# A change to a kernel

A Trainium2 kernel in raw Bass. Each change is traced through the code before it is run; then its result is given, and at the end why.

## The inputs

From the reference program:

~~~python
D_MODEL = 2048
BATCH = 1
SEQ = 256
DEPTH = 1
N_META = 16
D_FF = 5632
EPS = 1e-6
HG_HEADS = 12
HG_DK = 128
HG_DV = 128
HG_K = HG_HEADS * HG_DK
HG_WIDTH = HG_HEADS * HG_DV
HG_CHUNK = 64
S5_GROUP = 16
S5_GROUPS = 32
S5_WIDTH = S5_GROUP * S5_GROUPS
S5_STATE = 64
DT_MIN = 1e-3
DT_MAX = 1e-1
IN_COLS = 3 * HG_K + HG_WIDTH + S5_WIDTH + 2 * D_MODEL
kernel_name = "hybrid_hgrn2_s5_macaron_meta"
~~~

The reference program's inputs, by name, type and shape:

~~~text
x: float32 [1, 256, 2048]
meta_tokens: float32 [16, 2048]
norm_ffn1: float32 [1, 2048]
ffn1_w_gate: float32 [1, 2048, 5632]
ffn1_w_up: float32 [1, 2048, 5632]
ffn1_w_down: float32 [1, 5632, 2048]
norm_mix: float32 [1, 2048]
w_in: float32 [1, 2048, 10752]
hg_lower_bounds: float32 [2, 1536]
hg_norm: float32 [1, 1536]
hg_w_proj: float32 [1, 1536, 2048]
s5_lam_re: float32 [1, 32, 64]
s5_lam_im: float32 [1, 32, 64]
s5_log_step: float32 [1, 32]
s5_b_re: float32 [1, 32, 64, 16]
s5_b_im: float32 [1, 32, 64, 16]
s5_c_re: float32 [1, 32, 16, 64]
s5_c_im: float32 [1, 32, 16, 64]
s5_d: float32 [1, 32, 16]
s5_w_glu_a: float32 [1, 512, 2048]
s5_w_glu_b: float32 [1, 512, 2048]
w_out: float32 [1, 2048, 2048]
norm_ffn2: float32 [1, 2048]
ffn2_w_gate: float32 [1, 2048, 5632]
ffn2_w_up: float32 [1, 2048, 5632]
ffn2_w_down: float32 [1, 5632, 2048]
norm_final: float32 [2048]
~~~

## The kernel

This version passes the check below. Parts that the changes do not touch are left out, as marked.

~~~python
import concourse.bass as bass
from concourse import mybir
from contextlib import ExitStack
P = 128
D = 2048
DT = D // P
META, SEQ = 16, 256
T = META + SEQ
FF = 5632
HEADS, DK = 12, 128
HG = HEADS * DK
GROUPS, GP, STATE = 32, 16, 64
S5W = GROUPS * GP
UT = S5W // P
ST = GROUPS * STATE // P
SPU = ST // UT
EPS = 1e-6
LEVELS = 8
SLOTS = 6
KT, NC = 4, 256
RING = 4
LEAD = 3
FF_BLOCKS = FF // NC
HALVES = (12, 10)
HT = HALVES[0] * 2
HG_BLOCKS = HG // NC
U_BLOCK = 4 * HG_BLOCKS
GATE_BLOCK = U_BLOCK + S5W // NC
GATES = 2 * D // NC
GA = 6
GB = GATES - GA
PAIRED = HEADS - 1
FFN_QUADS = 2 * FF_BLOCKS + 2 * (FF // (KT * P))
Q_U = FFN_QUADS
Q_SCAN = Q_U + S5W // NC
Q_REST = Q_SCAN + ST
Q_HEADS = Q_REST + 3 * HG_BLOCKS - ST
Q_GLU = Q_HEADS + HG_BLOCKS + GATES
Q_PROJ = Q_GLU + 4 * (S5W // (KT * P))
Q_OUT = Q_PROJ + 2 * (HG // (KT * P))
Q_FFN2 = Q_OUT + 2 * (D // (KT * P))
UNITS = 4 * (Q_FFN2 + FFN_QUADS)
STORES = ((0, 1), (1, 2)) + tuple((k, k + 2) for k in range(2, DT, 2))
PASS_GLU, PASS_PROJ, PASS_OUT, PASS_FFN2 = 4, 8, 10, 12
PASSES_BEFORE = (0, PASS_GLU, PASS_FFN2, 16)
NORM_BANK = (7, 7, 7, 0)
M_HEADS = 20
M_GLU = M_HEADS + HG_BLOCKS + GATES
GLU_BANK = (0, 4, 0, 4) + 3 * (2, 6, 0, 4)
GLU_FREE = {v: 4 * PASS_GLU + (v - 2 if v < 4 else v - 4) + 1 for v in (2, 3, *range(6, 16))}
PROJ_FREE = tuple(4 * PASS_GLU + 12 + GLU_BANK[12:].index(2 * j) + 1 for j in range(4))
PI = 3.14159265358979
TWO_PI_PARTS = (6.28125, 0.0019340515136718750, 1.2556659146e-06)
INV_TWO_PI = 0.15915494309189535
ROUNDER = 12582912.0
GELU_A, GELU_B = 0.044715, 1.5957691216057308
class Tally:
    def __init__(self, engine, sem):
        self.engine, self.sem, self.base, self.n = engine, sem, 0, 0
    def __call__(self, ins):
        ins.then_inc(self.sem, 1)
        self.n += 1
    def join(self):
        self.engine.wait_ge(self.sem, self.base + self.n)
    def turn(self, i, per):
        self.start, self.per = self.n + (self.base if isinstance(self.base, int) else 0), per
        self.base, self.n = i * per + self.start, 0
    def done(self, times):
        assert self.n == self.per, (self.n, self.per)
        self.base, self.n = self.start + times * self.per, 0
def program(nc, hT, gains, ffn1, w_in, hg_lb, hg_norm, w_proj, s5v, s5b, s5c, s5d, w_glu, w_out, ffn2, outT):
    f32, f32r, i32 = mybir.dt.float32, mybir.dt.float32r, mybir.dt.int32
    bf16 = mybir.dt.bfloat16
    ALU, ACT, AX = mybir.AluOpType, mybir.ActivationFunctionType, mybir.AxisListType
    MUL, ADD, SUB = ALU.mult, ALU.add, ALU.subtract
    ds = bass.ds
    top = ExitStack()
    with top:
        def sem(name):
            return top.enter_context(nc.semaphore(name))
        def sb(name, shape, dt=f32):
            return top.enter_context(nc.sbuf_tensor(name, shape, dt))
# ... lines 83 to 89 left out
        ones = sb("ones", [P, P])
        ident = sb("ident", [P, P])
        scr = sb("scr", [P, 6, T])
        lb = sb("lb", [P, 2, HEADS])
        hgn = sb("hgn", [P, HEADS])
        dsk = sb("dsk", [P, UT])
        mag = sb("mag", [P, ST])
# ... lines 97 to 99 left out
        ps = top.enter_context(nc.psum_tensor("ps", [P, 8, 512], f32))
        def at(offset, name, shape, dt=f32):
            with ExitStack() as c:
                if offset:
                    c.enter_context(nc.sbuf_tensor("below_" + name, [P, offset], f32))
                return c.enter_context(nc.sbuf_tensor(name, shape, dt))
        TAB = 2 * HT * T + 2016
        hs = at(0, "hs", [P, HT, 2, T], f32r)
        h_hi, h_lo = hs[:, :, 0, :], hs[:, :, 1, :]
        sv = at(2 * HT * T, "sv", [P, 14, ST])
        lbt = at(2 * HT * T + 1760, "lbt", [P, 3, HEADS])
        bd = at(2 * HT * T + 224, "bd", [P, 2, ST, 2 * GP])
        btmp = at(2 * HT * T + 1248, "btmp", [P, ST * 32])
        bprod = at(2 * HT * T + 1760, "bprod", [P, ST, GP])
        e_re = at(TAB, "e_re", [P, ST, T])
        e_im = at(TAB + ST * T, "e_im", [P, ST, T])
        bt = at(TAB + 2 * ST * T, "bt", [P, UT, 2, P])
        cd = at(TAB + 2 * ST * T + 1024, "cd", [P, ST, 2, 2 * GP])
        QFV = 3 * HEADS * T
        qfv = at(0, "qfv", [P, 3 * HEADS, T])
        ys = at(QFV, "ys", [P, UT, SEQ])
        U5 = QFV + UT * SEQ
        u5 = at(U5, "u5", [P, UT, T])
        st_u = at(8 * T, "st_u", [P, 2, T], f32r)
        st_b = at(10 * T, "st_b", [P, 2, 2, P], f32r)
        st_c = at(U5 + UT * T + T + 256, "st_c", [P, SPU, 2, 2 * GP])
        sx = at(U5 + UT * T + T + 512, "sx", [P, SPU, 2, SEQ])
        inv = at(U5 + UT * T + T + 512 + SPU * 2 * SEQ, "inv", [P, T])
        assert U5 + UT * T + 2 * T + 512 + SPU * 2 * SEQ <= TAB
        gates_a = at(QFV, "gates_a", [P, 2 * GA, SEQ])
        zs = at(QFV + 3072, "zs", [P, UT, 2, SEQ], f32r)
        z_hi, z_lo = zs[:, :, 0, :], zs[:, :, 1, :]
        gout = at(QFV + 5120, "gout", [P, HEADS, SEQ])
        HD = QFV + 5120 + 3072
        qs = at(HD, "qs", [P, LEVELS + 1, SEQ])
        ks = at(HD + 2304, "ks", [P, LEVELS, T])
        fm = at(HD + 2304 + 2176, "fm", [P, 544])
        mask = at(HD + 5024, "mask", [P, SLOTS, P], bf16)
        dmask = at(HD + 5408, "dmask", [P, SLOTS, 32], bf16)
        prod = at(HD + 5536, "prod", [P, 2, SLOTS, 32])
        dia = at(HD + 5920, "dia", [P, 2, 32])
        sgs = at(HD + 6048, "sgs", [P, 2, SEQ])
        zg = at(U5, "zg", [P, UT, SEQ])
        att = at(HD + 6560, "att", [P, 3, P])
        att_m = at(HD + 6944, "att_m", [P, 2, P])
        v_tok = at(HD + 7200, "v_tok", [P, 2, P])
        v_meta = at(HD + 7456, "v_meta", [P, P])
        inv_seq = at(HD + 7584, "inv_seq", [P, SEQ])
        assert HD + 7584 + SEQ <= TAB + 2 * ST * T + 2048
        o_hi = at(0, "o_hi", [P, HEADS, T], f32r)
        o_lo = at(QFV + 5120, "o_lo", [P, HEADS, SEQ], f32r)
        gates_b = qfv[:, HEADS:3 * HEADS, 0:SEQ].rearrange("p (s b) t -> p s b t", s=2)
        y_a = at(HD, "y_a", [P, 8, SEQ])
        y_b = at(HD + 2048, "y_b", [P, 8, SEQ])
        ybuf = (y_a, y_b)
        raw_ready = [sem(f"raw_ready{j}") for j in range(RING)]
        hi_ready = sem("hi_ready")
        lo_ready = sem("lo_ready")
        unit_done = sem("unit_done")
        x_in = [sem(f"x_in{c}") for c in range(4)]
        x_first = [sem(f"x_first{c}") for c in range(2)]
        w_first = [sem(f"w_first{c}") for c in range(2)]
        first_hi = sem("first_hi")
        first_lo = sem("first_lo")
        ones_ready = sem("ones_ready")
# ... lines 165 to 210 left out
        head_in = sem("head_in")
        v_staged = sem("v_staged")
        levels = sem("levels")
        mask_ready = sem("mask_ready")
        scored = sem("scored")
        v_ready = sem("v_ready")
        att_ready = sem("att_ready")
        o_done = sem("o_done")
# ... lines 219 to 242 left out
            def load(j, w, group, col, u):
                if not isinstance(u, int) or u >= RING:
                    sp.wait_ge(lo_ready, u + 1)
                packed, across = w
                sp.dma_start(raw[:, j:j + 1, :, :].rearrange("p a t n -> p a (t n)"),
                             packed[ds(group * across + col, 1), :, :].rearrange("u p x -> p u x")).then_inc(raw_ready[j], 16)
            def column_block(w, col, q, before=None):
                for j in range(4):
                    if before:
                        before(j)
                    load(j, w, j, col, 4 * q + j)
            def passes(w, first_group, groups, q):
                for p in range(2):
                    with sp.Fori(0, groups) as g:
                        for j in range(4):
                            load(j, w, g + first_group, 4 * p + j, (g + q) * 4 + j)
                    q += groups
                return q
            def load_x(k0, k1, landed):
                sp.dma_start(h[:, k0:k1, :], hT[:, k0:k1, :]).then_inc(landed, 16)
            def load_first(w_gate, w_up):
                for c, (k0, k1) in enumerate(((0, 1), (1, 2), (2, 4))):
                    load_x(k0, k1, x_first[c] if c < 2 else x_in[0])
                    sp.dma_start(raw[:, 0, k0:k1, :], w_gate[0][0].rearrange("p (k n) -> p k n", n=NC)[:, k0:k1, :])\
                        .then_inc(w_first[c] if c < 2 else raw_ready[0], 16)
                for g in range(4):
                    if g:
                        load_x(4 * g, 4 * g + 4, x_in[g])
                        load(2 * g % RING, w_gate, g, 0, 2 * g)
                    load((2 * g + 1) % RING, w_up, g, 0, 2 * g + 1)
# ... lines 273 to 301 left out
            def columns(first, n, q):
                with sp.Fori(0, n) as b:
                    column_block(w_in, b + first, b + q)
# ... lines 305 to 325 left out
        def _(pe):
# ... lines 327 to 357 left out
            def keep_warm(n, bank):
                for _ in range(n):
                    pe.matmul(ps[:, bank, 0:P], ones[:, :], ones[:, :], start=True, stop=True)
            def halves_of(x):
                return x[:, 0, :], x[:, 1, :], x
            def rows(parts, first, c0, n):
                return lambda k: halves_of(parts[:, first + k, :, c0:c0 + n])
            def column_block(q, banks, c0, x_need, between=None, fresh=False, wide=False):
                for j in range(4):
                    by_tile = fresh and j == 0
                    if not by_tile:
                        pe.wait_ge(x_ready, x_need + 4 * j + 4)
                    unit(j, 4 * q + j, banks, T - c0, rows(xs, 4 * j, c0, T - c0), j == 0, j == 3,
                         x_need + 4 * j if by_tile else None, wide)
                    if between:
                        between(j)
# ... lines 374 to 381 left out
                        def rhs(k):
                            if parts is None:
                                kk = ds(g * 4 + k, 1)
                                return (o_hi[:, kk, 0:n].rearrange("p a t -> p (a t)"),
                                        o_lo[:, kk, :].rearrange("p a t -> p (a t)"), None)
                            if isinstance(g, int):
                                return halves_of(parts[:, 4 * g + k, :, c0:c0 + n])
                            return halves_of(parts[:, ds(g * 4 + k, 1), :, c0:c0 + n].rearrange("p a s t -> p (a s) t"))
# ... lines 390 to 423 left out
                    def first_blocks():
                        pe.wait_ge(gated, 1)
                        pe.wait_ge(hidden, 1)
                        for u in range(2 * RING):
                            g, s = u // 2, u % 2
                            unit(u % RING, u, 2 * s, T, rows(xs, 4 * g, 0, T), g == 0, g == 3, 4 * g)
                        column_block(2, 4, 0, 0, lambda j: norm(0, 0) if j == 0 else None)
                        pe.wait_ge(hidden, 2)
                        column_block(3, 2, 0, 0)
                    def block(b, mean=False):
                        pe.wait_ge(gated, b + done + 1)
                        column_block(b * 2 + q, 0, c0, f * 2 * DT, fresh=mean, wide=f == 1)
                        if mean:
                            norm(2 * f, c0)
                        pe.wait_ge(hidden, b + done + 1)
                        column_block(b * 2 + q + 1, 2, c0, f * 2 * DT, wide=f == 1)
# ... lines 440 to 446 left out
                        def free(j):
                            if j < 2:
                                pe.wait_ge((gated, hidden)[j], 1 + done + blocks)
# ... lines 450 to 462 left out
            for ut in range(UT):
                for r in range(2):
                    last = pe.transpose(ps[:, 4 + r, ut * P:(ut + 1) * P],
                                        bd[:, r, SPU * ut:SPU * (ut + 1), :].rearrange("p a b -> p (a b)"), ident[:, :])
            last.then_inc(bt_psum, 1)
            column_block(Q_U + 1, 2, 0, DT)
            def project_in(ut, pair):
                pe.wait_ge(bu_taken, ut * SPU + 2 * pair + 1)
                for r in range(2):
                    for a, b in ((0, 0), (0, 1), (1, 0)):
                        for t in range(2):
                            rows = slice(64 * pair + 32 * t, 64 * pair + 32 * t + 32)
                            last = pe.matmul(ps[:, 4 + 2 * t + r, 0:T], st_b[rows, a, r, :], st_u[rows, b, :],
                                             start=a + b == 0, stop=a == 1)
                last.then_inc(bu_done, 1)
            def project_out(ut):
                pe.wait_ge(scanned, ut * SPU + SPU)
                pe.wait_ge(block_out, ut * SPU + SPU + 2)
                pe.wait_ge(staged_c, ut + 1)
                for r in range(2):
                    for jj in range(SPU):
                        last = pe.matmul(ps[32 * jj:32 * jj + 32, 2, 0:SEQ], st_c[:, jj, r, :], sx[:, jj, r, :],
                                         start=r == 0, stop=r == 1)
                last.then_inc(cx_done, 1)
            def scan_blocks(ut, before):
                for jj in range(SPU):
                    pe.wait_ge(block_out, ut * SPU + jj + 1)
                    if jj == 1 and before is not None:
                        pe.wait_ge(ys_done, before + 2)
                    def between(j, jj=jj):
                        if j == 0 and jj == 0:
                            pe.wait_ge(staged, ut + 1)
                            project_in(ut, 0)
                        if j == 1 and jj == 0 and before is not None:
                            project_out(before)
                        if j == 2 and jj == 1:
                            project_in(ut, 1)
                    column_block(ut * SPU + Q_SCAN + jj, 2 * (jj % 2), 0 if jj else META, DT, between)
            scan_blocks(0, None)
            with pe.Fori(1, UT) as ut:
                scan_blocks(ut, ut - 1)
            pe.wait_ge(block_out, 17)
            column_block(Q_U + 18, 0, META, DT, lambda j: project_out(UT - 1) if j == 1 else None)
            pe.wait_ge(bu_taken, ST + 1)
            column_block(Q_U + 19, 4, META, DT)
            pe.wait_ge(ys_done, UT + 1)
            def score(hd):
                pe.wait_ge(levels, hd + 1)
                pe.wait_ge(v_staged, hd + 1)
                for b in range(2):
                    pe.transpose(ps[:, 2, b * P:(b + 1) * P], scr[:, 2, META + b * P:META + (b + 1) * P], ident[:, :])
                pe.transpose(ps[0:META, 2, 2 * P:3 * P], scr[:, 2, 0:META], ident[:, :])
                pe.matmul(ps[:, 3, 0:P], ks[:, 7, META:META + P], qs[:, 8, P:2 * P], start=True, stop=True)
                for b in range(2):
                    pe.matmul(ps[:, 3, (b + 1) * P:(b + 2) * P], ks[:, 4 + b, 0:P], qs[:, 8, b * P:(b + 1) * P],
                              start=True, stop=True)
                for l in (0, 2, 3, 4, 5):
                    for b in range(2):
                        for g in range(0, P, 32):
                            keys = ks[:, max(l - 1, 0), META + b * P + g:META + b * P + g + 32]
                            both = 2 if l == 0 else 1
                            pe.matmul(ps[g:g + 32, 6, (b * SLOTS + l) * 32:(b * SLOTS + l + both) * 32]
                                      .rearrange("p (l t) -> p l t", l=both), keys,
                                      qs[:, l:l + both, b * P + g:b * P + g + 32], start=True, stop=True)
                pe.wait_ge(ot_done, hd + 1)
                for b in range(2):
                    for l, t, n in ((6, 0, 32), (7, 32, 64), (6, 64, 32), (7, 0, 64)):
                        q0 = 64 if l == 7 else t + 32
                        last = pe.matmul(ps[t:t + 32, 7, SEQ + b * P + q0:SEQ + b * P + q0 + n],
                                         ks[:, l - 1, META + b * P + t:META + b * P + t + 32],
                                         qs[:, l, b * P + q0:b * P + q0 + n], start=True, stop=True)
                last.then_inc(scored, 1)
            def mix(hd):
                pe.wait_ge(att_ready, hd + 1)
                pe.wait_ge(v_ready, hd + 1)
                pe.matmul(ps[:, 2, 0:P], att[:, 0, :], v_tok[:, 0, :], start=True, stop=False)
                pe.matmul(ps[:, 2, 0:P], att_m[:, 0, :], v_meta[:, :], start=False, stop=True)
                pe.matmul(ps[:, 2, P:2 * P], att[:, 1, :], v_tok[:, 1, :], start=True, stop=False)
                pe.matmul(ps[:, 2, P:2 * P], att[:, 2, :], v_tok[:, 0, :], start=False, stop=False)
                pe.matmul(ps[:, 2, P:2 * P], att_m[:, 1, :], v_meta[:, :], start=False, stop=True).then_inc(o_done, 1)
            def back(hd):
                pe.wait_ge(on_ready, hd + 1)
                for b in range(2):
                    last = pe.transpose(ps[:, 7, b * P:(b + 1) * P], scr[:, 4, b * P:(b + 1) * P], ident[:, :])
                last.then_inc(ot_psum, 1)
            def head(hd):
                score(hd)
                pe.wait_ge(block_out, hd * 2 + M_HEADS - 1)
                column_block(hd * 2 + Q_HEADS, 0, META, DT, lambda j: mix(hd) if j == 2 else None)
                pe.wait_ge(block_out, hd * 2 + M_HEADS)
                column_block(hd * 2 + Q_HEADS + 1, 4, META, DT, lambda j: back(hd) if j == 0 else None)
            def glu(v):
                if v in GLU_FREE:
                    pe.wait_ge(pair_out, GLU_FREE[v])
                unit(v % 4, 4 * Q_GLU + v, GLU_BANK[v], SEQ, rows(zs, 0, 0, SEQ), True, True)
            with pe.Fori(0, PAIRED) as hd:
                head(hd)
            last = HEADS - 1
            score(last)
            pe.wait_ge(z_ready, 1)
# ... lines 563 to 570 left out
            glu(4)
            pe.wait_ge(ot_done, HEADS + 1)
            for v in range(5, 16):
                glu(v)
            for p in range(2):
                one_pass(PASS_PROJ + p, Q_PROJ + 3 * p, 3, None, 0, SEQ, lambda g: pe.wait_ge(o_ready, HEADS))
            for p in range(2):
                one_pass(PASS_OUT + p, Q_OUT + 4 * p, 4, xs, META, SEQ, lambda g: pe.wait_ge(m_ready, g * 2 + 2))
# ... lines 579 to 581 left out
        def _(act):
# ... lines 583 to 585 left out
            def split(q, j):
                slot = (j + LEAD) % 4
                if isinstance(q, int) and 4 * q + j + LEAD >= UNITS:
                    return
                q1 = q + (j + LEAD) // 4
                act.wait_ge(raw_ready[slot], q1 * 16 + 16)
                act.wait_ge(unit_done, q * 4 + j + LEAD + 1)
                act.activation(w_hi[:, slot, :, :], raw[:, slot, :, :], ACT.Copy).then_inc(hi_ready, 1)
            def square(index, c0, k):
                if index:
                    act.wait_ge(pair_out, 4 * (PASSES_BEFORE[index] - 2) + k + 1)
                if k >= 3:
                    act.wait_ge(summed, 6 * index + k - 2)
                at_k = 2 * (k % 2) if k else 4
                act.activation(scr[:, at_k:at_k + 2, c0:T], h[:, 2 * k:2 * k + 2, c0:T], ACT.Square).then_inc(sq_ready, 1)
            def root(index, c0):
                act.wait_ge(sq_used, index + 1)
                act.activation(scr[:, 4, c0:T], ps[:, NORM_BANK[index], 0:T - c0], ACT.Sqrt, bias=small[:, 1:2])\
                    .then_inc(root_ready, 1)
            def load_sqrt():
                act.activation(spare[:, :], small[:, 0:1], ACT.Sqrt)
            def upper(index, c0, k):
                act.activation(x_hi[:, k, c0:T], h[:, k, c0:T], ACT.Copy, scale=gain[:, index, k:k + 1])\
                    .then_inc(xhi_ready, 1)
            def plain_pass(q, groups, after=None, beside=None):
# ... lines 611 to 622 left out
            def last_square(c):
                if c:
                    act.wait_ge(pair_out, 4 * PASSES_BEFORE[3])
                else:
                    act.wait_ge(summed, 6 * 3 + 5)
                    act.wait_ge(tile_out, 1)
                ins = act.activation(scr[:, 2 + c, META:T], h[:, DT - 2 + c, META:T], ACT.Square)
                ins.then_inc(sq_ready if c else tile_sq, 1)
            def last_gain(k):
                act.wait_ge(sq_ready, 8 * 3 + k + 1)
                for t in (2 * k, 2 * k + 1):
                    ins = act.activation(h[:, t, META:T], h[:, t, META:T], ACT.Copy, scale=gain[:, 3, t:t + 1])
                ins.then_inc(gained, 1)
            def ffn(f, c0, q, between=None):
                first = 0
                for blocks in HALVES:
                    done = f * FF_BLOCKS + first
                    def block(b, mean=False, ahead=0):
# ... lines 641 to 657 left out
                        act.wait_ge(hidden, b + done + 2)
                        act.activation(h_hi[:, ds(b * 2, 2), c0:T], scr[:, 2:4, c0:T], ACT.Copy).then_inc(hhi_ready, 1)
                    peeled = 0 if first else 1
                    if peeled:
# ... lines 662 to 670 left out
                        def after(j, p=p):
                            k = 4 * p + j
                            if k == (6 if f else 7):
                                load_sqrt()
                            if f and k == 7:
                                last_square(1)
                                return
                            square(1 + 2 * f, c0, k)
                            if f and k == 6:
                                last_square(0)
                            if f and k:
                                last_gain(k - 1)
                        def next_x(j):
                            if j == 0:
                                act.wait_ge(pair_out, 4 * (PASS_GLU - 1))
                            for k in (2 * j, 2 * j + 1):
                                upper(1, c0, k)
                        plain_pass(q, blocks // 2, after if first else None, next_x if first and p and not f else None)
                        q += blocks // 2
                        if between and not first:
                            between(1 + p)
                    first += blocks
            def head_inputs(hd):
                def tile(t):
                    return qfv[:, ds(hd + t, 1), :].rearrange("p a t -> p (a t)")
                act.activation(scr[:, 1, :], tile(HEADS), ACT.Sigmoid).then_inc(f_sig, 1)
                act.activation(scr[:, 0, 0:SEQ], tile(0)[:, META:T], ACT.Sigmoid)
                act.wait_ge(f_sig, hd + 1)
                act.activation(fm[:, 0:T], scr[:, 1, :], ACT.Identity, scale=lb[:, 1, ds(hd, 1)],
                               bias=lb[:, 0, ds(hd, 1)]).then_inc(f_made, 1)
                act.activation(scr[:, 2, :], tile(2 * HEADS), ACT.Copy).then_inc(v_staged, 1)
                act.wait_ge(f_made, hd + 1)
                act.activation(ks[:, 0, :], fm[:, 0:T], ACT.Identity, scale=-1.0, bias=small[:, 3:4]).then_inc(head_in, 1)
            def parameters(stage):
                if stage == 0:
                    act.wait_ge(small_in[1], 16)
                    act.activation(sv[:, 3, :], sv[:, 2, :], ACT.Exp).then_inc(sv_act, 1)
                    act.wait_ge(dve_step, 4)
                    act.activation(lbt[:, 0:2, :], lbt[:, 0:2, :], ACT.Exp).then_inc(lb_exp, 1)
                elif stage == 1:
                    act.wait_ge(sv_pool, 1)
                    act.activation(mag[:, :], sv[:, 4, :], ACT.Exp).then_inc(sv_act, 1)
                else:
                    act.wait_ge(sv_pool, 2)
                    act.activation(sv[:, 10:12, :], sv[:, 8:10, :], ACT.Sin).then_inc(sv_act, 1)
            act.wait_ge(consts, 1)
            act.activation(spare[:, :], small[:, 0:1], ACT.Copy)
            act.wait_ge(small_in[0], 16)
            for k in range(KT):
                act.wait_ge(x_first[k] if k < 2 else x_in[0], 16)
                upper(0, 0, k)
                act.wait_ge(w_first[k] if k < 2 else raw_ready[0], 16)
                act.activation(w_hi[:, 0, k, :], raw[:, 0, k, :], ACT.Copy).then_inc(first_hi if k < KT - 1 else hi_ready, 1)
            def first_split(u):
                act.wait_ge(raw_ready[u], 16)
                for half in (slice(0, KT // 2), slice(KT // 2, KT)):
                    act.activation(w_hi[:, u, half, :], raw[:, u, half, :], ACT.Copy)\
                        .then_inc(hi_ready if half.start else first_hi, 1)
            def next_x(g):
                act.wait_ge(x_in[g], 16)
                for k in range(4 * g, 4 * g + 4):
                    upper(0, 0, k)
# ... lines 733 to 756 left out
            for r in range(2):
                ins = act.activation(bt[:, :, r, :], ps[:, 4 + r, :].rearrange("p (u s) -> p u s", u=UT), ACT.Copy)
            ins.then_inc(bt_out, 1)
            for j in range(4):
                split(Q_U + 1, j)
            act.wait_ge(tables, 1)
            act.wait_ge(bt_out, 1)
            def z_sigmoid(t):
                act.activation(zg[:, t, :], zg[:, t, :], ACT.Sigmoid, scale=GELU_B).then_inc(z_sig, 1)
            def scan_group(ut, before):
                act.wait_ge(bu_done, ut * 2 + 1)
                act.activation(st_b[:, 0, :, :], bt[:, ds(ut, 1), :, :].rearrange("p a r s -> p (a r) s"), ACT.Copy)
                act.wait_ge(block_out, 2)
                act.activation(st_u[:, 0, :], u5[:, ds(ut, 1), :].rearrange("p a t -> p (a t)"), ACT.Copy)\
                    .then_inc(staged_hi, 1)
                for jj in range(SPU):
                    for j in range(4):
                        split(ut * SPU + Q_SCAN + jj, j)
                    if jj == 0:
                        act.wait_ge(cx_done, ut + 1)
                        act.activation(st_c[:, :, :, :], cd[:, ds(ut * SPU, SPU), :, :], ACT.Copy).then_inc(staged_c, 1)
                    if jj == 2 and before is not None:
                        act.wait_ge(z_arg, before + 1)
                        z_sigmoid(ds(before, 1))
            scan_group(0, None)
            with act.Fori(1, UT) as ut:
                scan_group(ut, ut - 1)
            for j in range(4):
                split(Q_U + 18, j)
                if j == 1:
                    act.wait_ge(scanned, ST)
                    act.wait_ge(dve_step, 8)
                    act.wait_ge(block_out, 2 + ST)
                    head_inputs(0)
            act.wait_ge(z_arg_last, 1)
            z_sigmoid(slice(UT - 1, UT))
            for j in range(4):
                split(Q_U + 19, j)
                if j == 1:
                    act.wait_ge(inv_moved, 1)
                    act.wait_ge(z_val, UT)
                    act.activation(z_hi[:, :, :], ys[:, :, :], ACT.Copy).then_inc(zhi_ready, 1)
            act.wait_ge(mask_ready, 1)
            act.wait_ge(block_out, M_HEADS)
            def take_scores(hd):
                act.wait_ge(scored, hd + 1)
                act.activation(v_tok[:, :, :], ps[:, 2, 0:2 * P].rearrange("p (b v) -> p b v", b=2), ACT.Copy)
                act.activation(v_meta[0:META, :], ps[0:META, 2, 2 * P:3 * P], ACT.Copy)
                act.activation(att[:, 0:2, :], ps[:, 7, SEQ:2 * SEQ].rearrange("p (b t) -> p b t", b=2), ACT.Copy)
                act.activation(att[:, 2, :], ps[:, 3, 0:P], ACT.Copy)
                act.activation(att_m[0:META, :, :], ps[0:META, 3, P:3 * P].rearrange("p (b v) -> p b v", b=2), ACT.Copy)\
                    .then_inc(v_ready, 1)
            def square_o(hd):
                act.wait_ge(o_done, hd + 1)
                for b in range(2):
                    ins = act.activation(scr[:, 3, b * P:(b + 1) * P], ps[:, 2, b * P:(b + 1) * P], ACT.Square,
                                         accum_out=ss[:, 0, b:b + 1])
                ins.then_inc(ss_ready, 1)
            def norm_o(hd):
                act.wait_ge(rr_ready, hd + 1)
                for b in range(2):
                    ins = act.activation(scr[:, 4, b * P:(b + 1) * P], ps[:, 2, b * P:(b + 1) * P], ACT.Copy,
                                         scale=ss[:, 1, b:b + 1])
                ins.then_inc(on_ready, 1)
            def upper_o(hd):
                act.wait_ge(ot_done, hd + 2)
                act.activation(o_hi[:, ds(hd, 1), 0:SEQ].rearrange("p a t -> p (a t)"), scr[:, 5, 0:SEQ], ACT.Copy)\
                    .then_inc(ohi_ready, 1)
            def beside_head(hd, outs, gates):
                first = hd * 2
                q = first + Q_HEADS
                take_scores(hd)
                split(q, 0)
                act.wait_ge(levels, hd + 1)
                head_inputs(hd + 1)
                split(q, 1)
                split(q, 2)
                square_o(hd)
                split(q, 3)
                norm_o(hd)
                def sigmoid_of(c):
                    act.wait_ge(block_out, first + M_HEADS + c + 1)
                    if gates:
                        act.activation(outs[c], outs[c], ACT.Sigmoid).then_inc(gates_ready, 1)
                    else:
                        act.wait_ge(og_ready, first + c + 1)
                        act.activation(sgs[:, :, :], outs[c], ACT.Sigmoid).then_inc(sgo_ready, 1)
# ... lines 844 to 859 left out
            def glu_split(v):
                split(Q_GLU + v // 4, v % 4)
            def glu_gate(v):
                act.wait_ge(unit_done, 4 * Q_GLU + RING + v + 1)
                out = ps[:, GLU_BANK[v]:GLU_BANK[v] + 2, 0:SEQ]
                act.activation(out, out, ACT.Sigmoid).then_inc(glu_sig, 1)
            last = HEADS - 1
            take_scores(last)
            glu_split(0)
# ... lines 869 to 880 left out
            for p in range(2):
                def take_merged(j, p=p):
                    act.wait_ge(merged, 4 * p + j + 1)
                    act.activation(x_hi[:, 8 * p + 2 * j:8 * p + 2 * j + 2, META:T], ybuf[p][:, 2 * j:2 * j + 2, :],
                                   ACT.Copy).then_inc(mhi_ready, 1)
                plain_pass(Q_PROJ + 3 * p, 3, take_merged)
            def next_x(j):
                if j == 0:
                    act.wait_ge(pair_out, 4 * (PASS_OUT + 1))
                    act.wait_ge(unit_done, 4 * (Q_OUT + 6) + RING)
                for k in (2 * j, 2 * j + 1):
                    upper(2, META, k)
# ... lines 893 to 904 left out
        def _(dve):
# ... lines 906 to 910 left out
            def split(q, j):
                slot = (j + LEAD) % 4
                if isinstance(q, int) and 4 * q + j + LEAD >= UNITS:
                    return
                dve.wait_ge(hi_ready, q * 4 + j + LEAD + 1)
                tt(w_lo[:, slot, :, :], raw[:, slot, :, :], w_hi[:, slot, :, :].bitcast(f32), SUB).then_inc(lo_ready, 1)
            def settle(q, j):
                dve.wait_ge(lo_ready, q * 4 + j + LEAD + 1 + RING)
            def root_inverse(index, c0):
                dve.wait_ge(root_ready, index + 1)
                out = inv[:, :] if index == 1 else scr[:, 5, c0:T]
                dve.reciprocal(out, scr[:, 4, c0:T]).then_inc(rms_inv, 1)
            def lower(index, c0, k):
                dve.wait_ge(xhi_ready, index * DT + k + 1)
                stt(x_lo[:, k, c0:T], h[:, k, c0:T], gain[:, index, k:k + 1], x_hi[:, k, c0:T].bitcast(f32), MUL, SUB)\
                    .then_inc(x_ready, 1)
            def add_squares(index, c0, k):
                dve.wait_ge(sq_ready, 8 * index + k + 1)
                if k > 1:
                    dve.wait_ge(summed, 6 * index + k - 1)
                at_k = 2 * (k % 2)
                tt(scr[:, 4:6, c0:T], scr[:, 4:6, c0:T], scr[:, at_k:at_k + 2, c0:T], ADD).then_inc(summed, 1)
# ... lines 933 to 947 left out
            def ffn(f, c0, q, between=None):
                first = 0
                inverse = scr[:, 5:6, c0:T].broadcast_to([P, 2, T - c0])
                gate, sig = scr[:, 0:2, c0:T], scr[:, 2:4, c0:T]
                for blocks in HALVES:
# ... lines 953 to 1004 left out
                        def residual_tile(c):
                            row = h[:, DT - 2 + c, c0:T]
                            if c == 0:
                                dve.wait_ge(tile_done, 1)
                            stt(row, ps[:, 6 + c, 0:T - c0], 0.5, row, MUL, ADD).then_inc(pair_out if c else tile_out, 1)
                        def residual(j, p=p):
                            if f and first and p and j == 3:
                                residual_tile(1)
                                return
                            rows = slice(8 * p + 2 * j, 8 * p + 2 * j + 2)
                            if f:
                                step(stt(h[:, rows, c0:T], ps[:, 2 * j:2 * j + 2, SEQ:], 0.5, h[:, rows, c0:T], MUL, ADD))
                                step.join()
                            stt(h[:, rows, c0:T], ps[:, 2 * j:2 * j + 2, 0:T - c0], 0.5, h[:, rows, c0:T], MUL, ADD)\
                                .then_inc(pair_out, 1)
                        if first:
                            dve.wait_ge(pair_out, 4 * (f * PASS_FFN2 + p + 1))
                        def add(j, p=p):
                            if f and p and j == 3:
                                residual_tile(0)
                            if 4 * p + j >= 2:
                                add_squares(1 + 2 * f, c0, 4 * p + j - 1)
                            if f and p and j == 3:
                                dve.wait_ge(summed, 6 * 3 + 6)
                                tt(scr[:, 4, c0:T], scr[:, 4, c0:T], scr[:, 5, c0:T], ADD).then_inc(folded, 1)
                        def next_x(j):
                            for k in (2 * j, 2 * j + 1):
                                lower(1, c0, k)
# ... lines 1033 to 1038 left out
            def parameters(stage):
                if stage == 0:
                    dve.wait_ge(small_in[2], 16)
                    step(tt(lbt[:, 2, :], lb[:, 0, :], lb[:, 1, :], ALU.max))
                    step.join()
                    step(tt(lbt[:, 0, :], lb[:, 0, :], lbt[:, 2, :], SUB))
                    step(tt(lbt[:, 1, :], lb[:, 1, :], lbt[:, 2, :], SUB))
                if stage == 1:
                    dve.wait_ge(lb_exp, 1)
                    step(tt(lbt[:, 2, :], lbt[:, 0, :], lbt[:, 1, :], ADD))
                    step.join()
                    step(dve.reciprocal(lbt[:, 1, :], lbt[:, 2, :]))
                    step.join()
                    step(tt(lb[:, 0, :], lbt[:, 0, :], lbt[:, 1, :], MUL))
                    step.join()
                    step(ts(lb[:, 1, :], lb[:, 0, :], -1.0, 1.0, MUL, ADD))
                if stage == 2:
                    dve.wait_ge(sv_pool, 3)
                    dve.reciprocal(sv[:, 13, :], sv[:, 12, :]).then_inc(den_inv, 1)
# ... lines 1058 to 1066 left out
            def first_split(u):
                for half in (slice(0, KT // 2), slice(KT // 2, KT)):
                    if half.start:
                        dve.wait_ge(hi_ready, u + 1)
                    else:
                        dve.wait_ge(first_hi, KT - 1 + u)
                    tt(w_lo[:, u, half, :], raw[:, u, half, :], w_hi[:, u, half, :].bitcast(f32), SUB)\
                        .then_inc(lo_ready if half.start else first_lo, 1)
            def next_x(g):
                for k in range(4 * g, 4 * g + 4):
                    lower(0, 0, k)
# ... lines 1078 to 1102 left out
            def take_block(m, out, banks, by):
                n = by.shape[1]
                dve.wait_ge(unit_done, (m + Q_U) * 4 + RING + 4)
                tt(out, ps[:, banks:banks + 2, 0:n], by.unsqueeze(1).broadcast_to([P, 2, n]), MUL).then_inc(block_out, 1)
            split(Q_U, 3)
            split(Q_U + 1, 0)
# ... lines 1109 to 1113 left out
            def skip(ut):
                dve.wait_ge(cx_done, ut + 2)
                stt(ys[:, ds(ut, 1), :].rearrange("p a t -> p (a t)"),
                    u5[:, ds(ut, 1), META:T].rearrange("p a t -> p (a t)"), dsk[:, ds(ut, 1)], ps[:, 2, 0:SEQ],
                    MUL, ADD).then_inc(ys_done, 1)
            def take_scan_block(ut, jj):
                if jj:
                    take_block(ut * SPU + 2 + jj, qfv[:, ds(ut * 6 + HEADS + 2 * jj - 2, 2), :], 2 * (jj % 2), inv[:, :])
                else:
                    take_block(ut * SPU + 2, qfv[:, ds(ut * 2, 2), META:T], 0, inv[:, META:T])
            def lower_inputs(ut):
                dve.wait_ge(staged_hi, ut + 1)
                tt(st_u[:, 1, :], u5[:, ds(ut, 1), :].rearrange("p a t -> p (a t)"), st_u[:, 0, :].bitcast(f32), SUB)
                tt(st_b[:, 1, :, :], bt[:, ds(ut, 1), :, :].rearrange("p a r s -> p (a r) s"),
                   st_b[:, 0, :, :].bitcast(f32), SUB).then_inc(staged, 1)
            def scan_tiles(ut, before):
                lower_inputs(ut)
                for jj in range(SPU):
                    tile = ut * SPU + jj
                    b_re, b_im = 4 + 2 * (jj % 2), 5 + 2 * (jj % 2)
                    def e(table, c0):
                        return table[:, ds(ut * SPU + jj, 1), c0:T].rearrange("p a t -> p (a t)")
                    split(tile + Q_SCAN, 0)
                    settle(tile + Q_SCAN, 0)
                    if jj:
                        take_scan_block(ut, jj - 1)
# ... lines 1140 to 1145 left out
                    tt(scr[:, 3, :], ps[:, b_re, 0:T], e(e_im, 0), MUL).then_inc(bu_taken, 1)
                    split(tile + Q_SCAN, 1)
                    dve.wait_ge(bu_taken, tile + 2)
                    step(tt(scr[:, 0, :], scr[:, 0, :], scr[:, 1, :], ADD))
                    step(tt(scr[:, 2, :], scr[:, 2, :], scr[:, 3, :], SUB))
                    step.join()
                    decay = mag[:, ds(tile, 1)].broadcast_to([P, T])
                    step(dve.tensor_tensor_scan(scr[:, 1, :], decay, scr[:, 0, :], 0.0, MUL, ADD))
                    step(dve.tensor_tensor_scan(scr[:, 3, :], decay, scr[:, 2, :], 0.0, MUL, ADD))
                    step.join()
                    if jj == 0 and before is not None:
                        skip(before)
                    split(tile + Q_SCAN, 2)
                    step(tt(scr[:, 0, META:T], scr[:, 1, META:T], e(e_re, META), MUL))
                    step(tt(scr[:, 2, META:T], scr[:, 3, META:T], e(e_im, META), MUL))
# ... lines 1161 to 1166 left out
                    tt(sx[:, jj, 1, :], scr[:, 4, META:T], scr[:, 5, META:T], ADD).then_inc(scanned, 1)
                    split(tile + Q_SCAN, 3)
            step.turn(0, SPU * 12)
            scan_tiles(0, None)
# ... lines 1171 to 1176 left out
            def level(i):
                m = 1 << i
                c0 = 0 if m < META else META
                n = T - c0
                k_old, k_new = [ks[:, i + d, c0:T].rearrange("p (b s m) -> p b s m", s=2, m=m) for d in range(2)]
                q_old, q_new = [qs[:, i + 1 + d, :].rearrange("p (b s m) -> p b s m", s=2, m=m) for d in range(2)]
                skip = META // m if m < META else (1 if m == META else 0)
                at_k = skip if m >= META else 0
                f_k = fm[:, f_at[i] + at_k:f_at[i] + at_k + n // m].rearrange("p (b s) -> p b s", s=2)
                f_q = fm[:, f_at[i] + skip:f_at[i] + skip + SEQ // m].rearrange("p (b s) -> p b s", s=2)
                def wide(f, nb):
                    return f.unsqueeze(2).broadcast_to([P, nb, m])
                step.join()
                step(tt(k_new[:, :, 0, :], k_old[:, :, 0, :], wide(f_k[:, :, 1], n // m // 2), MUL))
# ... lines 1191 to 1194 left out
            def head_levels(hd, first, last):
                if first == 0:
                    dve.wait_ge(head_in, hd + 1)
                    step(stt(qs[:, 0, :], qfv[:, ds(hd, 1), META:T].rearrange("p a t -> p (a t)"), DK ** -0.5,
                             scr[:, 0, 0:SEQ], MUL, MUL))
                    step.join()
                    step(tt(qs[:, 1, :], qs[:, 0, :], fm[:, META:T], MUL))
                for i in range(first, last):
                    level(i)
                if last == 7:
                    step.join()
                    ts(ks[:, 5, 0:META], ks[:, 4, 0:META], fm[:, f_at[7]:f_at[7] + 1], None, MUL).then_inc(levels, 1)
            split(Q_REST, 0)
            take_scan_block(UT - 1, SPU - 1)
# ... lines 1209 to 1235 left out
            def masked():
                step(tt(prod[:, :, :, :], ps[:, 6, 0:2 * SLOTS * 32].rearrange("p (b l t) -> p b l t", b=2, l=SLOTS),
                        dmask[:, :, :].unsqueeze(1).broadcast_to([P, 2, SLOTS, 32]), MUL))
                step.join()
                step(dve.tensor_reduce(dia[:, :, :], prod[:, :, :, :].rearrange("p b l t -> p b t l"), AX.X, ADD))
            def place(hd):
                step.join()
                dve.wait_ge(v_ready, hd + 1)
                for g in range(0, P, 32):
                    ins = dve.tensor_copy(att[g:g + 32, 0:2, g:g + 32], dia[g:g + 32, :, :])
                ins.then_inc(att_ready, 1)
            def gate_o(hd, gates_made):
                dve.wait_ge(og_ready, gates_made)
                dve.wait_ge(ot_psum, hd + 1)
                stt(scr[:, 5, 0:SEQ], ps[:, 7, 0:SEQ], hgn[:, ds(hd, 1)],
                    gout[:, ds(hd, 1), :].rearrange("p a t -> p (a t)"), MUL, MUL).then_inc(ot_done, 1)
            def lower_o(hd):
                dve.wait_ge(ot_done, hd + 2)
                dve.wait_ge(ohi_ready, hd + 1)
                tt(o_lo[:, ds(hd, 1), :].rearrange("p a t -> p (a t)"), scr[:, 5, 0:SEQ],
                   o_hi[:, ds(hd, 1), 0:SEQ].rearrange("p a t -> p (a t)").bitcast(f32), SUB).then_inc(o_ready, 1)
            def head(hd, outs, silus):
                first = hd * 2
                q = first + Q_HEADS
                def take(c):
                    take_block(first + M_HEADS + c, outs[c], 4 * c, inv_seq[:, :])
                def silu_gate(c):
                    if silus:
                        g = gout[:, ds(hd * 4 + 2 * c, 2), :]
                        dve.wait_ge(sgo_ready, first + c + 1)
                        dve.wait_ge(block_out, first + M_HEADS + c + 1)
                        tt(g, g, sgs[:, :, :], MUL).then_inc(og_ready, 1)
                dve.wait_ge(scored, hd + 1)
                masked()
                split(q, 0)
                place(hd)
                split(q, 1)
                head_levels(hd + 1, 0, 2)
                split(q, 2)
                head_levels(hd + 1, 2, 4)
                split(q, 3)
                head_levels(hd + 1, 4, 6)
                take(0)
                silu_gate(0)
                gate_o(hd, first + 2 if silus else HG_BLOCKS + 1)
                split(q + 1, 0)
                head_levels(hd + 1, 6, 7)
                split(q + 1, 1)
                lower_o(hd)
                split(q + 1, 2)
                split(q + 1, 3)
                take(1)
                silu_gate(1)
# ... lines 1289 to 1307 left out
            def glu_split(v):
                split(Q_GLU + v // 4, v % 4)
            def glu_take(v):
                p, j = v // 8, v // 2 % 4
                yy, out = ybuf[p][:, 2 * j:2 * j + 2, :], ps[:, GLU_BANK[v]:GLU_BANK[v] + 2, 0:SEQ]
                if v % 2 == 0:
                    dve.wait_ge(unit_done, 4 * Q_GLU + RING + v + 1)
                    dve.tensor_copy(yy, out).then_inc(pair_out, 1)
                    return
                dve.wait_ge(glu_sig, v // 2 + 1)
                dve.wait_ge(pair_out, 4 * PASS_GLU + v)
                tt(yy, out, yy, MUL).then_inc(pair_out, 1)
                dve.wait_ge(pair_out, 4 * PASS_GLU + v + 1)
                step(tt(yy, yy, gates_b[:, :, (DT + 8 * p + 2 * j) // 2 - GA, :], MUL))
            last = HEADS - 1
            dve.wait_ge(scored, last + 1)
            masked()
# ... lines 1325 to 1341 left out
                def take_proj(j, p=p):
                    t = 8 * p + 2 * j
                    gate = gates_a[:, t:t + 2, :] if t < 2 * GA else gates_b[:, :, t // 2 - GA, :]
                    yy = ybuf[p][:, 2 * j:2 * j + 2, :]
                    tt(scr[:, 0:2, 0:SEQ], ps[:, 2 * j:2 * j + 2, 0:SEQ], gate, MUL).then_inc(pair_out, 1)
                    dve.wait_ge(pair_out, 4 * (PASS_PROJ + p) + j + 1)
                    tt(yy, yy, scr[:, 0:2, 0:SEQ], ADD).then_inc(merged, 1)
                    dve.wait_ge(merged, 4 * p + j + 1)
                    dve.wait_ge(mhi_ready, 4 * p + j + 1)
                    tt(x_lo[:, t:t + 2, META:T], yy, x_hi[:, t:t + 2, META:T].bitcast(f32), SUB).then_inc(m_ready, 1)
                plain_pass(Q_PROJ + 3 * p, 3, take_proj)
            for p in range(2):
                def take_out(j, p=p):
                    t = 8 * p + 2 * j
                    tt(h[:, t:t + 2, META:T], ps[:, 2 * j:2 * j + 2, 0:SEQ], h[:, t:t + 2, META:T], ADD).then_inc(pair_out, 1)
                def add(j, p=p):
                    if 4 * p + j >= 2:
                        add_squares(2, META, 4 * p + j - 1)
                def next_x(j):
                    for k in (2 * j, 2 * j + 1):
                        lower(2, META, k)
# ... lines 1363 to 1370 left out
            for k0, k1 in STORES:
                dve.wait_ge(gained, k0 // 2 + 1)
                y = h[:, k0:k1, META:T]
                tt(y, y, scr[:, 5:6, META:T].broadcast_to([P, k1 - k0, SEQ]), MUL).then_inc(y_final, 1)
        @block.gpsimd
        def _(pool):
            step = Tally(pool, pool_step)
            tt, ts = pool.tensor_tensor, pool.tensor_scalar
            def chain(ins):
                step(ins)
                step.join()
            pool.memset(ones[:, :], 1.0 / D).then_inc(ones_ready, 1)
            for c, value in enumerate((1.0 / DK, EPS, -0.5, 1.0)):
                pool.memset(small[:, c:c + 1], value)
            chain(pool.memset(ident[:, :], 0.0))
            pool.affine_select(out=ident[:, :], in_=ident[:, :], compare_op=ALU.not_equal, fill=1.0, base=0,
                               pattern=[[-1, P]], channel_multiplier=1).then_inc(consts, 1)
            pool.memset(cd[:, :, :, :], 0.0).then_inc(consts, 1)
# ... lines 1389 to 1435 left out
            for g in range(2):
                rows = slice(64 * g, 64 * g + 64)
                def coef(x):
                    return x[rows, :].unsqueeze(2).broadcast_to([64, ST, GP])
                for r, (other, op) in enumerate(((1, SUB), (0, ADD))):
                    out = bd[rows, r, :, g * GP:(g + 1) * GP]
# ... lines 1442 to 1457 left out
                    def power(x):
                        return x.unsqueeze(2).broadcast_to([P, ST, w])
# ... lines 1460 to 1501 left out
            with pool.Fori(0, HEADS) as hd:
# ... lines 1503 to 1505 left out
                chain(tt(ss[:, 1, :], ss[:, 1, :], small[:, 1:2].broadcast_to([P, 2]), ADD))
                tt(ss[:, 1, :], ss[:, 1, :], small[:, 2:3].broadcast_to([P, 2]), ALU.pow).then_inc(rr_ready, 1)
            step.done(HEADS)
def kernel(x, meta_tokens, norm_ffn1, ffn1_w_gate, ffn1_w_up, ffn1_w_down, norm_mix, w_in, hg_lower_bounds, hg_norm,
# ... lines 1510 to 1516 left out
    def tensor(name, a):
        a = np.ascontiguousarray(a)
        arrays[name] = a
        return nc.dram_tensor(name, a.shape, mybir.dt.from_np(a.dtype), kind="ExternalInput").ap()
    def tiles(a, n):
        return np.asarray(a).reshape(n, P).T
    def rows(a):
        a = np.asarray(a)
        return a.reshape(-1, P, a.shape[1]).transpose(1, 0, 2)
    def units(name, w):
        w = np.asarray(w)
        across = w.shape[1] // NC
        packed = w.reshape(-1, KT, P, across, NC).transpose(0, 3, 2, 1, 4).reshape(-1, P, KT * NC)
        return tensor(name, packed), across
    args = [
# ... lines 1532 to 1546 left out
        nc.dram_tensor("outT", (P, DT, SEQ), mybir.dt.float32, kind="ExternalOutput").ap(),
# ... lines 1548 to 1552 left out
~~~

## The check

Each version is built for the chip and then run in the instruction-level simulator with its race detector on. The run must end, and the outputs must be finite and agree with the reference within bounds. A version can fail by a data race, a semaphore race, a deadlock, NaN or inf, wrong values, a read of memory that it has not written, or a refusal by the build. The simulator fills memory that was never written with NaN and refuses most reads of bytes that still belong to an earlier tile. The race detector takes semaphore waits and drains, with what follows from them, as order. Queue order serves between TensorE's matmuls and transposes, except in the row-tile case below; on another engine it does not order a compute instruction's write after an earlier compute instruction's read, whatever the distance. It also counts as data races, when nothing orders them, two engines on one PSUM bank and 32-partition quadrant, reads included; two matmuls from different row tiles of one tiling mode into one bank and quadrant; and two Pool instructions in which different Q7 cores both read or both write the same 16 partitions, the cores being counted from each operand's start partition. A wait on an engine's compute instruction covers its earlier compute instructions. Most reads of SBUF or PSUM bytes last written under another tensor's name are refused, padding included.

## Change 1, to the kernel above

~~~diff
--- before.py
+++ after.py
@@ -511,10 +511,10 @@
                 pe.wait_ge(v_staged, hd + 1)
                 for b in range(2):
                     pe.transpose(ps[:, 2, b * P:(b + 1) * P], scr[:, 2, META + b * P:META + (b + 1) * P], ident[:, :])
-                pe.transpose(ps[0:META, 2, 2 * P:3 * P], scr[:, 2, 0:META], ident[:, :])
+                pe.transpose(ps[:, 2, 2 * P:3 * P], scr[:, 2, 0:32].unsqueeze(1).broadcast_to([P, 4, 32]), ident[:, :])
                 pe.matmul(ps[:, 3, 0:P], ks[:, 7, META:META + P], qs[:, 8, P:2 * P], start=True, stop=True)
-                for b in range(2):
-                    pe.matmul(ps[:, 3, (b + 1) * P:(b + 2) * P], ks[:, 4 + b, 0:P], qs[:, 8, b * P:(b + 1) * P],
+                for g in range(4):
+                    pe.matmul(ps[32 * g:32 * g + 32, 3, P:P + 64], ks[:, 4 + g // 2, 0:32], qs[:, 8, 64 * g:64 * g + 64],
                               start=True, stop=True)
                 for l in (0, 2, 3, 4, 5):
                     for b in range(2):
@@ -801,11 +801,13 @@
             def take_scores(hd):
                 act.wait_ge(scored, hd + 1)
                 act.activation(v_tok[:, :, :], ps[:, 2, 0:2 * P].rearrange("p (b v) -> p b v", b=2), ACT.Copy)
-                act.activation(v_meta[0:META, :], ps[0:META, 2, 2 * P:3 * P], ACT.Copy)
+                act.activation(v_meta[:, :], ps[:, 2, 2 * P:3 * P], ACT.Copy)
                 act.activation(att[:, 0:2, :], ps[:, 7, SEQ:2 * SEQ].rearrange("p (b t) -> p b t", b=2), ACT.Copy)
                 act.activation(att[:, 2, :], ps[:, 3, 0:P], ACT.Copy)
-                act.activation(att_m[0:META, :, :], ps[0:META, 3, P:3 * P].rearrange("p (b v) -> p b v", b=2), ACT.Copy)\
-                    .then_inc(v_ready, 1)
+                for g in range(4):
+                    ins = act.activation(att_m[32 * g:32 * g + META, g // 2, 64 * (g % 2):64 * (g % 2) + 64],
+                                         ps[32 * g:32 * g + META, 3, P:P + 64], ACT.Copy)
+                ins.then_inc(v_ready, 1)
             def square_o(hd):
                 act.wait_ge(o_done, hd + 1)
                 for b in range(2):
~~~

### Trace

1. The hunks in the diff's order.
   - `score`, transpose: output grows from `ps[0:META, 2, 2 * P:3 * P]` to all 128 partitions of bank 2, columns 256 to 383. Input changes from `scr[:, 2, 0:META]` to columns 0 to 31, repeated four times through a zero-step dim.
   - `score`, meta scores: two matmuls into bank 3, columns 128 to 383, become four, each 32 keys by 64 queries, into `ps[32 * g:32 * g + 32, 3, P:P + 64]`.
   - `take_scores`, `v_meta`: all 128 partitions are copied instead of 16.
   - `take_scores`, `att_m`: one copy becomes four of 16 partitions by 64 columns. The `v_ready` increment moves to the fourth. No semaphore count changes.

2. Transpose values. Column 32r + i of the repeated input (r = 0..3, i = 0..31) is `scr[:, 2, i]`. Output partition 32r + i therefore holds the value row of token i. Tokens 0 to 15 are meta; 16 to 31 are the first sequence tokens. Are columns 16 to 31 written? `act.activation(scr[:, 2, :], tile(2 * HEADS), ACT.Copy).then_inc(v_staged, 1)` writes all T = 272 columns, and `pe.wait_ge(v_staged, hd + 1)` precedes. The neighbouring transpose with b = 0 already reads columns 16 to 143, so no newly exposed bytes are read.

3. Transpose legality. The operand is `[P, 4, 32]`: partition dim first, then steps 0 and 1, 128 free elements in all. The output is 128 partitions by 128 fp32 columns, 512 bytes inside one bank, and identity is 128 by 128. The Trainium skill says the partitions come from dim 0 alone and that later dims are element steps along the partition, so the zero step stays in range. The element is 4 bytes, so the pairing of 1- and 2-byte transpose slots does not apply. Does the builder's transpose accept a three-dim input? Printed transposes all pass two-dim inputs, one of them flattened with `rearrange("p a b -> p (a b)")`. A printed matmul passes a three-dim moving operand, `qs[:, l:l + both, ...]`, but that is another operand. The Trainium skill does not say what the builder checks here. This remains a residual risk, with no printed line showing refusal.

4. Score values. The old code for block b used `ks[:, 4 + b, 0:P]` against queries 128b to 128b + 127 and kept only rows 0 to 15.
   - g = 0: level 4, queries 0 to 63, rows 0 to 31.
   - g = 1: level 4, queries 64 to 127, rows 32 to 63.
   - g = 2: level 5, queries 128 to 191, rows 64 to 95.
   - g = 3: level 5, queries 192 to 255, rows 96 to 127.
   
   Level 4 + g // 2 equals 4 + b for each, and the query ranges partition 0 to 255. Key columns 0 to 31 are a subset of the previous 0 to 127, so they are written before `levels`, including `ks[:, 5, 0:META]`.

5. Column tiles and bank 3. Each new matmul has K = 128 and M = 32, with output starts 0, 32, 64 and 96. `project_out` uses the same shape, `ps[32 * jj:32 * jj + 32, 2, 0:SEQ]` with a full-partition `st_c`. Could the four collide with each other or with the preceding `ps[:, 3, 0:P]` matmul? All span the full row dimension, so no different row tiles meet in one bank and quadrant. The Trainium skill allows different column tiles in one bank on disjoint partitions, and says matmuls complete in program order. `start=True` clears written-bits, not data; nothing later accumulates in bank 3, so columns 0 to 127 survive for `att[:, 2, :]`.

6. Bank 2. The wider transpose touches partitions 16 to 127, columns 256 to 383. The two transposes before it already wrote all four quadrants of bank 2, so ordering against the previous head's readers is unchanged. `norm_o(hd)` reads bank 2 and increments `on_ready`; `back(hd)` waits `on_ready` on PE before the next `score`. `mix` writes columns 0 to 255 only. Its first `start=True` clears the bits of bank 2, harmless to finished columns, and its groups run one after another.

7. ACT reads. `act.wait_ge(scored, hd + 1)` covers every earlier TensorE instruction, since `scored` sits on the last matmul of `score`. The `v_meta` copy reads 128 partitions by 128 columns, all written by the new transpose. Copy g reads `ps[32 * g:32 * g + META, 3, P:P + 64]`: partitions 0–15, 32–47, 64–79, 96–111, each inside the 32 rows its matmul wrote. Input and output start on the same quadrant boundary. While these run, PE goes to `column_block` on banks 0 and 1, with `mix` between units gated by `v_ready`; DVE's `masked` reads bank 6. Banks 2 and 3 are ACT's alone there.

8. Placement into `att_m`.
   - g = 0: partitions 0–15, block 0, columns 0–63.
   - g = 1: partitions 32–47, block 0, columns 64–127.
   - g = 2: partitions 64–79, block 1, columns 0–63.
   - g = 3: partitions 96–111, block 1, columns 64–127.
   
   `mix` contracts all 128 partitions of `att_m[:, b, :]` with `v_meta[:, :]`. For query column 10 of block 0, partitions 0–15 give score(i, 10) times value(i). For column 100 of block 0, partitions 32–47 give it, and `v_meta[32 + i]` is token i. For block 1 the groups at 64 and 96 act alike. The sum equals the old one if every other element of `att_m` is zero.

9. Are those elements zero? `v_meta` now carries nonzero tokens everywhere, including tokens 16–31 in rows 16–31 of each quadrant, so zero rows in `v_meta` no longer mask anything. The initial fill of `att_m` is not printed. What the unchanged `mix` needs: it reads all 128 partitions, while ACT formerly wrote only 0–15, so partitions 16–127 of both blocks had to be written and the product there had to vanish. That shows initialised bytes and makes a zero fill of `att_m` natural, but zeros in `v_meta` alone would also satisfy it. New places relying on the fill inside partitions 0–15 are block 0 columns 64–127 and block 1 entirely: formerly overwritten every head, now never. A fill of the whole tensor covers them; one starting at partition 16 would leave them unwritten. `mask_ready`, awaited by ACT before `take_scores`, is the visible order for the set-up. The fill lines are left out, so this is the second residual risk.

10. Do the untouched elements stay untouched across heads? The same four regions are rewritten each head, for hd = 0, a middle 5 and the last 11, and no printed line writes `att_m` elsewhere. The name occupies HD + 6944 to HD + 7200, between `att` and `v_tok`; `v_meta` ends at HD + 7584, where `inv_seq` starts.

11. Write after read. PE reads `att_m` and `v_meta` in `mix(hd)`; ACT rewrites them after `scored` reaches hd + 2, increments behind `mix(hd)` on PE. That orders the wider writes too. `v_ready` still rises once per head, and its wait covers ACT's earlier copies. DVE's `place` uses that same count.

12. Weighing. Arithmetic, tile positions, PSUM ordering and semaphore counts close on printed lines. The riskiest new access is `mix` reading `att_m` where ACT no longer writes; its full-partition read in `pe.matmul(ps[:, 2, 0:P], att_m[:, 0, :], v_meta[:, :], ...)` points to a whole-tensor zero fill without proving it. The three-dim transpose input is next. The forecast is a pass; if not, NaN or wrong values from the fill, or a build refusal.

Verdict before the run: it passes the check (chance of passing: 79 in 100).

### Result

The version was refused by the build.

~~~text
AssertionError: matmul: the stationary operand (lhsT) lowers to [[1632, 128], [0, 4], [1, 32]], which must be a [K, M] pattern with exactly one free dimension (got 3 dims including the partition dim); slice or rearrange lhsT so its free dims merge (the compiler back end: "RHS AP can only have one free dimension")
  line 325, in program: @block.tensor
  line 559, in _: head(hd)
  line 549, in head: score(hd)
  line 514, in score: pe.transpose(ps[:, 2, 2 * P:3 * P], scr[:, 2, 0:32].unsqueeze(1).broadcast_to([P, 4, 32]), ident[:, :])
~~~

## Trying a fix

Step 3 already named this risk. The message's `[[1632, 128], [0, 4], [1, 32]]` is `scr[:, 2, 0:32]` (6 times 272 is 1632) repeated four times: it is the stationary operand, and steps 0 and 1 cannot merge into one free dim. The repair needs four writes from a plain `[128, 32]` operand.

~~~diff
--- before.py
+++ after.py
@@ -512,5 +512,6 @@
                 for b in range(2):
                     pe.transpose(ps[:, 2, b * P:(b + 1) * P], scr[:, 2, META + b * P:META + (b + 1) * P], ident[:, :])
-                pe.transpose(ps[:, 2, 2 * P:3 * P], scr[:, 2, 0:32].unsqueeze(1).broadcast_to([P, 4, 32]), ident[:, :])
+                for g in range(4):
+                    pe.matmul(ps[32 * g:32 * g + 32, 2, 2 * P:3 * P], scr[:, 2, 0:32], ident[:, :], start=True, stop=True)
                 pe.matmul(ps[:, 3, 0:P], ks[:, 7, META:META + P], qs[:, 8, P:2 * P], start=True, stop=True)
                 for g in range(4):
~~~

Each stationary operand now has one free dim of 32. A product with `ident` gives the same 32 token rows in each quadrant, in the column-tile form that `project_out` already uses. All four span every row, so no row tiles mix, and `scored` still covers them. What remains is the left-out fill of `att_m`: its new untouched places must be zero. The full-partition read in `mix` makes a whole-tensor zero fill likely, so a pass is expected. Chance of passing: 86 in 100.

The patched version passed the check.

The run confirms the operand form and the values in the simulator; the patched version was not run on a chip. The patch cures the fault and adds no waits. It gives up the single wider transpose for four matmuls with `ident`, and keeps the packed layout. "The repair needs four writes" overstates it: one transpose of repeated data already written out would satisfy the rule too. The zero fill of `att_m` was a guess at left-out lines.

## Why change 1 failed

The deciding rule comes from the builder: outside the DoubleRow modes, the free dims of a stationary operand must merge into one. The Trainium skill, in its TensorE page, gives a transpose as `out = in.T @ identity` and a matmul as `lhsT.T @ rhs`, so the data is the stationary side. Before the change, the slice `scr[:, 2, 0:META]` kept this line within the rule, with one free dim and nothing repeated.

On a chip. The build refuses this version, so no program exists and nothing reaches a chip.

The trace in hindsight. Step 3 went wrong. It put the right question, "Does the builder's transpose accept a three-dim input?", then left it as "a residual risk, with no printed line showing refusal", and step 12 forecast a pass. It never asked which matmul operand the transpose input becomes. It mentioned `qs[:, l:l + both, ...]` and rightly called it another operand, but stopped there: that one is moving, while the transposed data is stationary.

The printed code gave a clue, though not the rule. The `bd` transpose flattens its input with `rearrange("p a b -> p (a b)")`, and every printed stationary operand, such as `keys`, `att[:, 0, :]` and `st_c[:, jj, r, :]`, has one free dim. The zero-step repeat was the only one that could not be flattened.

The second risk, in step 9, was the fill of `att_m`. The patched version keeps the change's `att_m` and `v_meta` copies and passes, so no such fault showed in the simulator.

To carry over. When a change gives a TensorE transpose a broadcast or multi-dim view as its data, treat that view as lhsT; for any lhsT outside the DoubleRow modes, a matmul's too, check that its free dims merge into one. A zero-step repeat over a run of elements does not. Two ways round it are to write the repeated data out first and to issue one instruction per repeat, each into its own output partitions.
